# A change to a kernel

A Trainium2 kernel in raw Bass for eight cores. Each change is traced through the code before it is run; then its result is given, and at the end why.

## The inputs

From the reference program:

~~~python
D_MODEL = 1024
BATCH = 1
SEQ = 1024
DEPTH = 2
CHUNK = 64
HEAD_DIM = 64
A_HEADS = 8
A_LEFT_CHUNKS = 8
A_MAX_REL = 256
B_Q_HEADS = 8
B_KV_HEADS = 2
B_GROUP = B_Q_HEADS // B_KV_HEADS
B_WINDOW = 128
B_LEFT_CHUNKS = B_WINDOW // CHUNK - 1
ROPE_THETA = 10000.0
RMS_EPS = 1e-6
WIDTH_A = A_HEADS * HEAD_DIM
WIDTH_B = B_Q_HEADS * HEAD_DIM
KV_WIDTH_B = B_KV_HEADS * HEAD_DIM
SPLITS = (WIDTH_A, WIDTH_A, WIDTH_A, WIDTH_A, WIDTH_B, KV_WIDTH_B, KV_WIDTH_B, WIDTH_B, D_MODEL, D_MODEL)
D_IN = sum(SPLITS)
kernel_name = "hybrid_chunked_relbias_swa_sink_gated_merge"
_drawn_inputs = setup_inputs
def setup_inputs(seed: int = 0) -> dict:
    key = jax.random.key(seed)
    ks = jax.random.split(key, 10)
    x = jax.random.normal(ks[0], (BATCH, SEQ, D_MODEL), jnp.float32)
    offsets = jax.random.randint(ks[1], (BATCH,), 0, 100000, dtype=jnp.int32)
    positions = offsets[:, None] + jnp.arange(SEQ, dtype=jnp.int32)[None, :]
    norm_g = 1.0 + 0.05 * jax.random.normal(ks[2], (DEPTH, D_MODEL), jnp.float32)
    w_in = jax.random.normal(ks[3], (DEPTH, D_MODEL, D_IN), jnp.float32) * D_MODEL ** -0.5
    rel_bias = 0.5 * jax.random.normal(ks[4], (DEPTH, A_HEADS, 2 * A_MAX_REL + 1), jnp.float32)
    sinks = 0.5 * jax.random.normal(ks[5], (DEPTH, B_Q_HEADS), jnp.float32)
    w_a_out = jax.random.normal(ks[6], (DEPTH, WIDTH_A, D_MODEL), jnp.float32) * WIDTH_A ** -0.5
    w_b_out = jax.random.normal(ks[7], (DEPTH, WIDTH_B, D_MODEL), jnp.float32) * WIDTH_B ** -0.5
    w_out = jax.random.normal(ks[8], (DEPTH, D_MODEL, D_MODEL), jnp.float32) * D_MODEL ** -0.5
    final_g = 1.0 + 0.05 * jax.random.normal(ks[9], (D_MODEL,), jnp.float32)
    return {"x": x, "positions": positions, "norm_g": norm_g, "w_in": w_in,
            "rel_bias": rel_bias, "sinks": sinks, "w_a_out": w_a_out,
            "w_b_out": w_b_out, "w_out": w_out, "final_g": final_g}
def setup_inputs(seed=0):
    import zlib
    import numpy as np
    out = dict(_drawn_inputs(seed))
    spreads = {}
    factors = {'norm_g': 6.359, 'sinks': 8.0}
    for name, (base, spread) in spreads.items():
        noise = np.random.default_rng([zlib.crc32(name.encode()), seed]).standard_normal(out[name].shape)
        drawn = base * np.exp(spread * noise) if base else spread * noise
        out[name] = __import__('jax').numpy.asarray(drawn.astype(out[name].dtype))
    for name, factor in factors.items():
        out[name] = (out[name] * factor).astype(out[name].dtype)
    return out
~~~

## The kernel

This version passes the check below. Parts that the changes do not touch are left out, as marked.

~~~python
from collections import namedtuple
from contextlib import ExitStack
import concourse.bass as bass
import numpy as np
from concourse import mybir
F32 = mybir.dt.float32
F32R = mybir.dt.float32r
I32 = mybir.dt.int32
ACT = mybir.ActivationFunctionType
ALU = mybir.AluOpType
CORES = 8
P = 128
DEPTH = 2
# ... lines 14 to 16 left out
HD = 64
HEADS = 8
# ... lines 19 to 23 left out
HALF = HD // 2
# ... lines 25 to 29 left out
KC = D // P
ST = SEQ // P
# ... lines 32 to 38 left out
NA = 3
NB = 5 * P
HT = ([3, 4, 5, 6, 7, 0, 1, 2], [3, 4, 5, 6, 7])
HT0 = (0, len(HT[0]))
ROOTS = [(0, [3], 1), (0, [4], 2), (0, [5], 3), (0, [6, 7], 5), (0, [0, 1, 2], 8),
         (1, [3, 4, 5], 26), (1, [6, 7], 28), (2, [7], 32)]
ROOT1 = 5
SW = (LEFT["A"] + 1) * P
TW = 2 * A_MAX_REL + 1
EXT = SW + P - 1
TAB_STEPS = 17
# ... lines 50 to 53 left out
def plan_units():
    units = []
# ... lines 56 to 66 left out
OF_LAYER = [[t for t in UNITS if t.l == l] for l in range(DEPTH)]
# ... lines 68 to 74 left out
BLOCKS = [[("vA", 0), ("vA", 1), ("kA", 0), ("qA", 0), ("kA", 1), ("qA", 1), ("kA", 2), ("qA", 2), ("vA", 2), ("vA", 3),
# ... lines 76 to 82 left out
NW = len(BLOCKS[0])
W = {(l, *b): l * NW + i for l in range(DEPTH) for i, b in enumerate(BLOCKS[l])}
def block_id(n):
    kind, i = BLOCKS[n // NW][n % NW]
# ... lines 87 to 102 left out
PIECES, PN = [], {}
def add_piece(l, kind, a, b, blocks, tiles):
    PN[l, kind, a, b] = len(PIECES)
    PIECES.append(Piece(len(PIECES), l, kind, a, b, [W[(l, *x)] for x in blocks], tiles))
    return len(PIECES) - 1
def v_pieces(l, half, tiles):
    return [add_piece(l, "V", half, t, [("vA", 2 * half), ("vA", 2 * half + 1)], [t]) for t in tiles]
def k_pieces(l, p, parts=None):
    return [add_piece(l, "K", p, i, [("kA", p)], [None]) for i in parts or range(3 if l == 0 else 2)]
def q_pieces(p):
    return [add_piece(0, "Q", p, i, [("qA", p)], [None]) for i in range(2)]
def kv_pieces(l):
    return [add_piece(l, "KV", 0, a, [("kB", 0), ("vB", 0)], [a, a + 1]) for a in KBT[l][::2]]
def qb_pieces(l, half):
    tiles = ([3, 4], [5, 6], [7]) if l == 0 else ([7],)
    return [add_piece(l, "QB", half, i, [("qB", 2 * half), ("qB", 2 * half + 1)], ts) for i, ts in enumerate(tiles)]
def z_pieces(l):
    if l == 0:
        return [add_piece(0, "Z", b, i, [("zA", b) if b < 4 else ("zB", b - 4)], [None]) for b in range(8) for i in range(2)]
# ... lines 122 to 143 stand in the diff
V_FIRST[1] = [n for t in HT[1] for half in range(2) for n in v_pieces(1, half, [t])]
QA = [add_piece(1, "QA", half, 0, [("qA", 2 * half), ("qA", 2 * half + 1)], [7]) for half in range(2)]
spread(1, QA, -2, -2)
spread(1, k_pieces(1, 0), -1, -1)
spread(1, k_pieces(1, 1), 0, 0)
spread(1, kv_pieces(1), 1, 1)
spread(1, qb_pieces(1, 0), 2, 2)
spread(1, k_pieces(1, 2), 2, 2)
spread(1, k_pieces(1, 3), 3, 3)
spread(1, qb_pieces(1, 1), 4, 4)
Z2 = z_pieces(1)
G2 = [add_piece(1, "G2", br, c, [("gAgB"[2 * br:2 * br + 2], 2 * c), ("gAgB"[2 * br:2 * br + 2], 2 * c + 1)], [7])
      for br in range(2) for c in range(4)]
for i, n in enumerate(Z2 + G2):
    spread(1, [n], 5 + i, 5 + i)
STAGED = ("KV", "QB", "QA", "Z2")
STEP0 = (-2, -2)
LAG_T, LAG_V, LAG_Y = 2, 3, 4
# ... lines 162 to 164 left out
    for s, some in FILL[l].items():
# ... lines 166 to 168 left out
OUT_AT, latest = {}, [-99, -99]
for x in PIECES:
    if x.n in ENDS:
        latest[x.l] = OUT_AT[x.n] = max(latest[x.l], ENDS[x.n] + (x.kind in STAGED))
def rank(kinds):
    no, out = 0, {}
    for x in PIECES:
        if x.kind in kinds:
# ... lines 177 to 179 left out
OUT_NO = rank(("V", "K", "Q", "KV", "QB", "QA", "Z"))
STAGE_NO, ROPE_NO = rank(STAGED), rank(("KV", "QB"))
KV_NO, G2_NO, Z2_NO = rank(("KV",)), rank(("G2",)), rank(("Z2",))
def staged_at(l, s):
# ... lines 184 to 189 stand in the diff
        LAST_PIECE[n] = x.n
for l in range(DEPTH):
    for s in sorted(FILL[l], reverse=True):
        for n, c, _ in FILL[l][s]:
            if c == 0:
                for w in PIECES[n].blocks:
# ... lines 196 to 202 left out
BEFORE1 = W[1, "kA", 1]
for n in range(BEFORE1, LATE1):
    SPLIT_AT[1].setdefault(max(FIRST_USE[n] - 2, -2), []).append(n)
EARLY = 6
# ... lines 207 to 218 left out
O_UNITS = ([(c, t) for c in range(4) for t in ([3, 4, 5], [6, 7])], [(c, [7]) for c in range(4)])
# ... lines 220 to 227 left out
def build(nc, x, positions, norm_g, weights, rel_bias, sinks, final_g, rope_freq, pad, out):
    ctx = ExitStack()
    with ctx:
        base = (nc.sbuf_base + 1023) // 1024 * 1024 - 512
        def at(name, shape, dt, kb):
            return nc.alloc_sbuf_tensor_at(name, shape, dt, offset=base + int(kb * 1024))
        def sem(name):
            return ctx.enter_context(nc.semaphore(name))
        def wait(eng, s, value):
            if value > 0:
                eng.wait_ge(s, value)
        hTb = [at(f"hTb{i}", [P, KC, NB], F32R, 20 * i) for i in range(2)]
        hTa = [at(f"hTa{i}", [P, KC, NA * P], F32R, 40 + 12 * i) for i in range(2)]
# ... lines 241 to 250 left out
        ext = at("ext", [DEPTH * HEADS, EXT], F32, 141)
        norm_row = [at("norm_row0", [P, D], F32, 96), at("norm_row1", [P, D], F32, 182)]
        k_st = [[[at(f"k0{q}{u}", [P, SEQ], F32R, (128, 160)[q] + 4 * u) for u in range(2)] for q in range(2)],
                [[at(f"k1{q}{u}", [P, NB], F32R, 40 + 5 * q + 2.5 * u) for u in range(2)] for q in range(HP)]]
# ... lines 255 to 261 stand in the diff
        vb_st = [at("vb0", [P, 6, KV_HEADS, 3, HD], F32R, 52), at("vb1", [P, 2, KV_HEADS, 3, HD], F32R, 183.5)]
        pt = [at(f"pt{i}", [P, 5, 2, P], F32R, 102 + 5 * i) for i in range(2)]
        ptb = [at(f"ptb{i}", [P, 2, 2, 2, P], F32R, 102 + 5 * i) for i in range(2)]
# ... lines 265 to 272 stand in the diff
        yg = [[at("yg_hi", [P, KC, NB], F32R, 136), at("yg_lo", [P, KC, NB], F32R, 156)],
              None]
# ... lines 275 to 286 left out
        cos_t = at("cos_t", [P, ST, HALF], F32, 203)
        sin_t = at("sin_t", [P, ST, HALF], F32, 204)
# ... lines 289 to 300 left out
        ang = at("ang", [P, 2, ST * HALF], F32, 96)
# ... lines 302 to 304 left out
        acc = ctx.enter_context(nc.psum_tensor("acc", [P, 8, 512], F32))
        ext_dram = nc.dram_tensor("ext_dram", [DEPTH * HEADS, EXT + 1], F32, kind="Internal").ap()
# ... lines 307 to 314 left out
        (table_in, rope_in, sinks_in, norm_in, pad_in, gain_in, out_s, ext_ready, ext_out, ident_s, tab, tab_act, no_sq,
         masks_set, bias_set, hi_act, hi_pool, lo_pool, lo_dve, sq_done, ms_in, ms_done, rt_done, rs_done,
         xs_done, ht_ps, ht_hi, ht_lo, pj_done, pj_hi, pj_out, rope_m, rope_o, rt_ps, vb_hi, z2_tanh, z2_out, g2_out,
         qk_done, sk_done, mx_done, ex_done, ri_done, pr_done, tr_done, ph_done, pl_done, av_done, y_half, y_mid, y_done,
         zy_done, yg_h, yg_l, g_done, sig_done, yo_done, mm_done, mt_ps, mg_h, mg_l, o_done, x_new, fin_y) = [
             sem(n) for n in (
                 "table_in rope_in sinks_in norm_in pad_in gain_in out_s ext_ready ext_out ident_s tab tab_act no_sq "
                 "masks_set bias_set hi_act hi_pool lo_pool lo_dve sq_done ms_in ms_done rt_done rs_done "
                 "xs_done ht_ps ht_hi ht_lo pj_done pj_hi pj_out rope_m rope_o rt_ps vb_hi z2_tanh z2_out g2_out "
# ... lines 324 to 332 stand in the diff
            return sum(engine(a) == engine(n) for a in SPLIT_ORDER[:NTH[n] + 1])
        def hi_done(n):
# ... lines 335 to 349 left out
        def used(n):
# ... lines 351 to 353 left out
            kind, b = BLOCKS[l][i]
# ... lines 355 to 394 left out
                return y1[:, b, :]
            return ya[:, b, :] if b < HP else yb[:, b - HP, :]
# ... lines 397 to 403 stand in the diff
            if x.l == 1:
                return slice(320 * x.b, 320 * x.b + 320)
            return slice(0, NA * P) if x.b == 0 else slice(NA * P + 320 * (x.b - 1), NA * P + 320 * x.b)
# ... lines 407 to 427 left out
        def _(sp):
            x_v = x.rearrange("(m p) c -> p m c", p=P)
            def load(n):
                if FORMER[n] is not None:
                    sp.wait_ge(*used(FORMER[n]))
                elif n >= OUT1:
                    sp.wait_ge(av_done, OF_LAYER[1][FIRST_B[1]].g)
                elif n >= NW:
                    sp.wait_ge(o_done, len(O_UNITS[0]))
                    sp.wait_ge(ht_ps, HT0[1] + 2)
                elif n >= 18:
                    sp.wait_ge(av_done, OF_LAYER[0][FIRST_B[0]].g)
                s = slot(n)
                raw = w_raw[:, s] if s < SLOTS else wx_raw[:, s - SLOTS]
                sp.dma_start(raw, weights[n // NW, block_id(n)]).then_inc(w_in[slot(n)], 16)
            def load_x(l, t):
                sp.dma_start(x_tile(l, t), x_v[:, t, :]).then_inc((x_in, x_res)[l][t], 16)
            def load_bias(h):
                sp.wait_ge(bias_out[0 if h < BIAS_BUFS else 1 if h < HEADS else 2], 16)
                sp.dma_start(bias[h % BIAS_BUFS][:, :], bias_dram[h]).then_inc(bias_in[h % BIAS_BUFS], 16)
            def bias_rows(i, first, end):
                src = bass.AP(ext_dram.tensor, first * (EXT + 1) + P - 1, [[EXT + 1, end - first], [-1, P], [1, SW]])
                sp.dma_start(bias_dram[first:end], src).then_inc(bias_out[i], 16)
            load_x(0, HT[0][0])
            sp.dma_start(norm_row[0][:, :], norm_g[0:1].to_broadcast([P, D])).then_inc(norm_in, 16)
# ... lines 453 to 456 left out
            sp.dma_start(table[:, :], rel_bias.rearrange("l h r -> (l h) r")).then_inc(table_in, 16)
# ... lines 458 to 460 left out
            sp.dma_start(nsink, sinks.to_broadcast([P, DEPTH * HEADS])).then_inc(sinks_in, 16)
# ... lines 462 to 464 left out
            sp.dma_start(pad_f[:, :], pad.to_broadcast([P, SEQ])).then_inc(pad_in, 16)
            load_x(0, HT[0][7])
# ... lines 467 to 472 stand in the diff
                load(n)
            for h in range(BIAS_BUFS):
                load_bias(h)
            def steps(l):
                for s in range(STEP0[l], STEPS[l]):
                    for n in LOAD_AT[l].get(s, ()):
                        load(n)
                    if l == 0 and s == -1:
                        bias_rows(1, BIAS_BUFS, HEADS)
                    if l == 0 and s == 12:
                        bias_rows(2, HEADS, DEPTH * HEADS)
                    for h in range(l * HEADS + BIAS_BUFS, (l + 1) * HEADS):
                        former = last_of_head(h - BIAS_BUFS)
                        if former.i == s:
                            sp.wait_ge(mx_done, former.g + 1)
                            load_bias(h)
            steps(0)
            for n in range(LATE0, NW - 2):
                load(n)
                if n == LATE0 + 8:
                    sp.wait_ge(yg_l, 2 * HP)
                    sp.dma_start(norm_row[1][:, :], norm_g[1:2].to_broadcast([P, D])).then_inc(norm_in, 16)
            sp.wait_ge(yo_done, 2 * KC)
            for t in QT[0]:
                load_x(1, t)
            sp.wait_ge(mg_l, KC)
# ... lines 499 to 503 left out
            sp.wait_ge(qk_done, END[1])
            sp.dma_start(g_row[:, :], final_g.to_broadcast([P, D])).then_inc(gain_in, 16)
            for n in range(OUT1 + 4, 2 * NW):
                load(n)
            for half in range(2):
                sp.wait_ge(fin_y, half + 1)
                cols = slice(half * D // 2, (half + 1) * D // 2)
                sp.dma_start(out[:, cols], y_fin[:, cols]).then_inc(out_s, 16)
            sp.wait_ge(out_s, 32)
        @block.gpsimd
        def _(pool):
# ... lines 515 to 520 left out
            def split_hi(n):
                if hi_engine(n) == "pool":
                    raw, hi, _ = w_parts(n)
                    pool.wait_ge(*landed(n))
                    pool.tensor_scalar(hi, raw, 1.0, 1.0, ALU.mult, ALU.mult).then_inc(hi_pool, 1)
            def split_lo(n):
                if lo_engine(n) == "pool":
                    raw, hi, lo = w_parts(n)
                    pool.wait_ge(*hi_done(n))
                    pool.tensor_tensor(lo, raw, hi.bitcast(F32), ALU.subtract).then_inc(lo_pool, 1)
            def split(n):
                split_hi(n)
                split_lo(n)
            n_masks = [0]
            def step(ins):
# ... lines 536 to 547 left out
            def padding():
                pool.wait_ge(pad_in, 16)
                step(pool.tensor_scalar(pad_bc[:, :], pad_f[:, :], 1.0, 1.0, ALU.mult, ALU.mult))
                for i, m in enumerate(QT[0]):
                    step(pool.tensor_scalar(mask_b[0:CHUNK, i, CHUNK:P], pad_bc[0:CHUNK, m * P - CHUNK:m * P].bitcast(F32),
                                            1.0, 1.0, ALU.mult, ALU.mult))
                assert n_masks[0] == MASK_STEPS
# ... lines 555 to 565 left out
            def probs(t):
# ... lines 567 to 571 left out
                    return
                for u in range(2):
                    s = s_pair(t)[:, u, 0:2 * P]
# ... lines 575 to 588 stand in the diff
                    for t in units[FIRST_B[l]:]:
                        if t.i == s + 1:
                            sinks_of(t)
                    if l == 1:
                        for n in SPLIT_AT[l].get(s, ()):
                            split(n)
                    if 0 <= s < len(units):
                        probs(units[s])
# ... lines 597 to 599 left out
                    if l == 0:
                        for n in SPLIT_AT[l].get(s, ()):
                            split(n)
            steps(0)
# ... lines 604 to 611 left out
        def _(pe):
# ... lines 613 to 616 left out
            def h_transposes(l, i):
                pe.wait_ge(xs_done, HT0[l] + i + 1)
# ... lines 619 to 627 left out
            def bank_free(n):
# ... lines 629 to 633 left out
                elif m in OUT_NO:
                    pe.wait_ge(pj_out, OUT_NO[m])
# ... lines 636 to 639 left out
            def piece(n, first, end):
# ... lines 641 to 657 left out
                if end == KC * len(x.tiles):
                    mm.then_inc(pj_done, 1)
            def turn(n):
                x = PIECES[n]
                pe.wait_ge(rope_o, STAGE_NO[n])
                wide = P if x.kind == "KV" else 2 * P
                for cb in range(wide // P):
                    for j in range(len(x.tiles)):
                        mm = pe.transpose(turned(n)[:, cb, j * P:j * P + P],
                                          rc[x.l][:, j * wide + cb * P:j * wide + cb * P + P], ident[:, :])
                mm.then_inc(rt_ps, 1)
            def qk(t):
# ... lines 670 to 674 left out
                if t.which == "A":
                    if t.m == QT[t.l][0] and t.u == 0:
                        pe.wait_ge(pj_out, OUT_NO[PN[0, "Q", t.p, 1]] if t.l == 0 else
                                   max(OUT_NO[PN[1, "QA", t.p // 2, 0]], OUT_NO[PN[1, "K", t.p, 1]]))
                    wait(pe, mx_done, t.g)
# ... lines 680 to 695 left out
                if t.m == QT[t.l][0] and t.p % 2 == 0:
                    half = t.p // 2
                    last = PN[t.l, "QB", half, 2 if t.l == 0 else 0]
                    pe.wait_ge(pj_out, max(OUT_NO[last], OUT_NO[PN[t.l, "KV", 0, 6]]))
                wait(pe, mx_done, t.g if t.i == FIRST_B[t.l] else t.g - 1)
# ... lines 701 to 708 left out
            def tr(t):
                pe.wait_ge(pr_done, t.g + 1)
                for i, (first, k) in enumerate(parts_of(t)):
                    g = GROUP0[t.g] + i
                    wait(pe, pl_done, g - 1)
# ... lines 714 to 723 left out
            def av(t):
                pe.wait_ge(pl_done, GROUP0[t.g + 1])
                wait(pe, y_done, t.g)
                if t.which == "A":
                    pe.wait_ge(pj_out, max(OUT_NO[v_piece(t, m)] for m in t.keys))
# ... lines 729 to 739 left out
            def steps(l):
                units = OF_LAYER[l]
# ... lines 742 to 751 stand in the diff
                        av(units[s - LAG_V])
            def gates_and_branches():
                pe.wait_ge(mx_done, END[0])
                pe.wait_ge(pl_done, GROUP0[END[0]])
                pe.wait_ge(pj_out, max(v for n, v in OUT_NO.items() if PIECES[n].l == 0))
                for i in range(KC):
                    for br, name in enumerate(("gA", "gB")):
                        n = W[0, name, i]
                        pe.wait_ge(*split_done(n))
                        wait(pe, sig_done, 2 * (i - 1) + br + 1)
# ... lines 762 to 771 left out
                    for br in range(2):
                        wait(pe, mm_done, 3 * (i - 1) + br + 1)
# ... lines 774 to 818 left out
            pe.wait_ge(g2_out, len(G2))
# ... lines 820 to 856 left out
        def _(act):
            copy = ACT.Copy
            n_squares = [0]
            def squares(l, t, c0, cols, part):
                wait(act, sq_done, n_squares[0] - 1)
# ... lines 862 to 864 left out
            def root(i):
                l, tiles, _ = ROOTS[i]
# ... lines 867 to 869 left out
            def split_hi(n):
                if hi_engine(n) == "act":
                    raw, hi, _ = w_parts(n)
                    act.wait_ge(*landed(n))
                    act.activation(hi, raw, copy).then_inc(hi_act, 1)
# ... lines 875 to 878 left out
            def evac_hi(n):
                x, ps = PIECES[n], bank(n)
                if x.kind in STAGED:
                    act.wait_ge(rt_ps, STAGE_NO[n])
# ... lines 883 to 889 stand in the diff
                    src = ps[:, 0:256].rearrange("p (j u c) -> p j u c", j=2, u=2)
                    ins = act.activation(v_tile(x.l, x.a, x.tiles[0])[:, :, 0:4:3, :], src, copy)
                elif x.kind == "K":
# ... lines 893 to 897 left out
                elif x.kind == "Q":
                    if x.a == 0:
                        act.wait_ge(ext_out, 16)
# ... lines 901 to 924 left out
                else:
                    b, half = x.a, x.b
# ... lines 927 to 930 left out
                    ins = act.activation(z_act[b % 2][:, 320 * half:320 * half + 320], ps[:, 0:320], ACT.Tanh, scale=0.5)
                ins.then_inc(pj_hi, 1)
            def z2_out_of(n):
                f = PIECES[n].a
                act.wait_ge(rt_ps, STAGE_NO[n])
                act.activation(z_row[:, 2 * f:2 * f + 2, :], turned(n)[:, :, 0:P], copy, scale=0.5).then_inc(z2_out, 1)
            def g2_out_of(n):
                x = PIECES[n]
                act.wait_ge(pj_done, n + 1)
                act.activation(gate_row[x.a][:, 2 * x.b:2 * x.b + 2, :],
                               bank(n)[:, 0:256].rearrange("p (k s) -> p k s", k=2), ACT.Tanh, scale=0.5).then_inc(g2_out, 1)
# ... lines 942 to 948 stand in the diff
                elif x.kind == "Z2":
                    act.wait_ge(pj_done, n + 1)
                    act.wait_ge(rt_ps, STAGE_NO[n] - 1)
                    act.activation(rc[1][:, :], bank(n)[:, 0:256], ACT.Tanh, scale=0.5).then_inc(z2_tanh, 1)
# ... lines 953 to 964 left out
            def p_hi(t):
                wait(act, av_done, t.g - 1)
                for i, (first, k) in enumerate(parts_of(t)):
                    g = GROUP0[t.g] + i
                    act.wait_ge(tr_done, g + 1)
                    if t.which == "A":
                        dst, src = pt[t.g % 2][:, first:first + k, 0, :], tr_bank(g)[:, 0:k * P].rearrange("p (n c) -> p n c", c=P)
# ... lines 972 to 983 left out
            def steps(l):
                units = OF_LAYER[l]
# ... lines 986 to 1009 stand in the diff
                    act.wait_ge(x_in[HT[0][i]], 16)
# ... lines 1011 to 1025 stand in the diff
            for b in range(2 * HP):
                gated_hi(b)
            for i in range(KC):
                for br in range(2):
                    act.wait_ge(g_done, 2 * i + br + 1)
                    wait(act, mm_done, 3 * (i - 1) + (1 if br == 0 else 3))
# ... lines 1032 to 1035 left out
            for f, (c, tiles) in enumerate(O_UNITS[0]):
                act.wait_ge(x_new, f + 1)
                for t in tiles:
# ... lines 1039 to 1066 left out
        def _(dve):
# ... lines 1068 to 1070 left out
            def angle_step(i):
                if i == 0:
                    dve.wait_ge(rope_in, 32)
                    dve.wait_ge(xs_done, len(HT[0]))
                    ins = dve.tensor_copy(pos_f[:, :], pos_i[:, :])
                elif i == 1:
                    ins = dve.tensor_tensor(a0.rearrange("p (m c) -> p m c", m=ST),
                                            pos_f[:, :].unsqueeze(2).to_broadcast([P, ST, HALF]),
                                            freq[:, :].unsqueeze(1).to_broadcast([P, ST, HALF]), ALU.mult)
                elif i == 2:
                    ins = dve.tensor_scalar(tn, a0, 1 / (2 * np.pi), None, ALU.mult)
                elif i == 3:
                    ins = dve.tensor_copy(tn_i, tn)
                elif i == 4:
                    ins = dve.tensor_copy(tn, tn_i)
                elif i < 9:
                    ins = dve.scalar_tensor_tensor(out=a0, in0=tn, scalar=-PI2[i - 5], in1=a0, op0=ALU.mult, op1=ALU.add)
                elif i == 13:
                    ins = dve.tensor_scalar(a1, a0, np.pi / 2, None, ALU.add)
                elif i == 16:
                    ins = dve.tensor_scalar(ang[:, :, :], ang[:, :, :], 3.1415925, -3.1415925, ALU.min, ALU.max)
                else:
                    a = a1 if i > 13 else a0
                    limit, beyond = (-np.pi, ALU.is_lt) if i in (11, 12) else (np.pi, ALU.is_gt)
                    if i in (9, 11, 14):
                        ins = dve.tensor_scalar(wrap[:, :], a, limit, -2 * limit, beyond, ALU.mult)
                    else:
                        ins = dve.tensor_tensor(a, a, wrap[:, :], ALU.add)
                ins.then_inc(tab, 1)
            def bias_rows():
                dve.wait_ge(table_in, 16)
                far = SW - CHUNK * 2 + P - 1 - A_MAX_REL
                dve.tensor_scalar(ext[:, 0:far], table[:, TW - 1:TW].to_broadcast([DEPTH * HEADS, far]),
                                  1 / SCALE, None, ALU.mult).then_inc(ext_ready, 1)
                dve.tensor_scalar(ext[:, far:EXT], table[:, TW - 1:TW - 1 - (EXT - far):-1], 1 / SCALE, None,
                                  ALU.mult).then_inc(ext_ready, 1)
            def inverse_root(i):
                l, tiles, sq = ROOTS[i]
                at_ = slice(tiles[0], tiles[-1] + 1)
                ms, y, t = ssq[:, l, at_], rstd[:, l, at_], rsq[:, l, at_]
                dve.wait_ge(sq_done, sq)
# ... lines 1112 to 1123 left out
            def over_rms(l, i):
                t = HT[l][i]
                dst = xs7[:, :] if l == 1 and t == QT[1][0] else x_tile(l, t)
                dve.scalar_tensor_tensor(out=dst, in0=x_tile(l, t), scalar=rstd[:, l, t:t + 1], in1=norm_row[l][:, :],
                                         op0=ALU.mult, op1=ALU.mult).then_inc(xs_done, 1)
            def h_lo(l, i):
                hi, lo = h_rows(HT[l][i])
# ... lines 1131 to 1133 left out
            def split_lo(n):
                if lo_engine(n) == "dve":
                    raw, hi, lo = w_parts(n)
                    dve.wait_ge(*hi_done(n))
                    dve.tensor_tensor(lo, raw, hi.bitcast(F32), ALU.subtract).then_inc(lo_dve, 1)
            def evac_lo(n):
                x, ps = PIECES[n], bank(n)
                dve.wait_ge(pj_hi, OUT_NO[n])
                if x.kind == "V":
                    v = v_tile(x.l, x.a, x.tiles[0])
                    ins = dve.tensor_tensor(v[:, :, 1:3, :], ps[:, 0:256].rearrange("p (j u c) -> p j u c", j=2, u=2),
                                            v[:, :, 0:4:3, :].bitcast(F32), ALU.subtract)
                elif x.kind == "K":
                    cols = k_cols(x)
                    for u in range(2):
                        k = k_buffer(x)[u]
                        ins = dve.tensor_tensor(k[rows_of(1 - u), cols], ps[rows_of(u), 0:cols.stop - cols.start],
                                                k[rows_of(u), cols].bitcast(F32), ALU.subtract)
                elif x.kind == "Q":
                    cols = slice(320 * x.b, 320 * x.b + 320)
                    for u in range(2):
                        q, src = q_st[0][x.a % 2][u], ps[rows_of(u), 0:320]
                        hi = q[rows_of(u), 0, cols].bitcast(F32)
                        dve.tensor_tensor(q[rows_of(u), 1, cols], src, hi, ALU.subtract)
                        ins = dve.tensor_tensor(q[rows_of(1 - u), 0, cols], src, hi, ALU.subtract)
                elif x.kind == "KV":
                    w = len(x.tiles) * P
                    cols = slice((x.tiles[0] - KBT[x.l][0]) * P, (x.tiles[0] - KBT[x.l][0]) * P + w)
                    for u in range(2):
                        src, hi = ps[rows_of(u), 0:w], kb_st[x.l][rows_of(u), u, u, cols].bitcast(F32)
                        dve.tensor_tensor(kb_st[x.l][rows_of(u), u, 1 - u, cols], src, hi, ALU.subtract)
                        ins = dve.tensor_tensor(kb_st[x.l][rows_of(1 - u), u, u, cols], src, hi, ALU.subtract)
                elif x.kind == "QB":
                    w = len(x.tiles) * P
                    c0 = (x.tiles[0] - QT[x.l][0]) * P
                    for u in range(2):
                        q = qb_st[x.l][x.a]
                        ins = dve.tensor_tensor(q[rows_of(1 - u), u:4:2, c0:c0 + w], turned(n)[rows_of(u), :, 0:w],
                                                q[rows_of(u), u:4:2, c0:c0 + w].bitcast(F32), ALU.subtract)
                elif x.kind == "QA":
                    for u in range(2):
                        h, src = slice(4 * x.a + u, 4 * x.a + 4, 2), turned(n)[rows_of(u), :, 0:P]
                        hi = q1_st[rows_of(u), h, 0, :].bitcast(F32)
                        dve.tensor_tensor(q1_st[rows_of(u), h, 1, :], src, hi, ALU.subtract)
                        ins = dve.tensor_tensor(q1_st[rows_of(1 - u), h, 0, :], src, hi, ALU.subtract)
                else:
                    z = z_act[x.a % 2][:, 320 * x.b:320 * x.b + 320]
                    ins = dve.scalar_tensor_tensor(out=z, in0=z, scalar=1.0, in1=ps[:, 0:320], op0=ALU.add, op1=ALU.mult)
                ins.then_inc(pj_out, 1)
            def rope(n):
                x = PIECES[n]
                nt, wide, t0 = len(x.tiles), 4 if x.kind == "KV" else 8, x.tiles[0]
                ps = bank(n).rearrange("p (m g c) -> p m g c", m=2, c=HALF)[:, 0:nt, 0:wide, :]
                dve.wait_ge(pj_done, n + 1)
                wait(dve, rt_ps, STAGE_NO[n] - 1)
                both = [v[x.l][:, 0:nt * wide * HALF] for v in (rc, rs)]
                for dst, tb in zip(both, (cos_t, sin_t)):
                    dve.tensor_tensor(dst.rearrange("p (m g c) -> p m g c", m=nt, c=HALF), ps,
                                      tb[:, t0:t0 + nt, :].unsqueeze(2).to_broadcast([P, nt, wide, HALF]),
                                      ALU.mult).then_inc(rope_m, 1)
                if x.kind == "KV":
                    dve.wait_ge(vb_hi, KV_NO[n])
                    v = vb_st[x.l][:, t0 - KBT[x.l][0]:t0 - KBT[x.l][0] + 2]
                    src = bank(n).rearrange("p (m i c) -> p m i c", m=2, c=HD)[:, :, 2:4, :]
                    for i in (0, 2):
                        dve.tensor_tensor(v[:, :, :, i, :], src, v[:, :, :, 1, :].bitcast(F32), ALU.subtract)
                dve.wait_ge(rope_m, 2 * ROPE_NO[n])
                c4, s4 = [v.rearrange("p (g t c) -> p g t c", t=2, c=HALF) for v in both]
                dve.tensor_tensor(c4[:, :, 0, :], c4[:, :, 0, :], s4[:, :, 1, :], ALU.subtract)
                dve.tensor_tensor(c4[:, :, 1, :], c4[:, :, 1, :], s4[:, :, 0, :], ALU.add).then_inc(rope_o, 1)
            def staged(n):
                x = PIECES[n]
                if x.kind in ("KV", "QB"):
                    rope(n)
                elif x.kind == "QA":
                    dve.wait_ge(pj_done, n + 1)
                    dve.wait_ge(rt_ps, STAGE_NO[n] - 1)
                    dve.tensor_copy(rc[1][:, :], bank(n)[:, 0:256]).then_inc(rope_o, 1)
                else:
                    dve.wait_ge(z2_tanh, Z2_NO[n])
                    dve.scalar_tensor_tensor(out=rc[1][:, :], in0=rc[1][:, :], scalar=1.0, in1=bank(n)[:, 0:256],
                                             op0=ALU.add, op1=ALU.mult).then_inc(rope_o, 1)
# ... lines 1216 to 1235 left out
            def recips(t):
                i = t.g % 8
                heads = slice(0, 1 if t.which == "A" else 2)
                dve.wait_ge(ex_done, t.g + 1)
                dve.reciprocal(rinv[:, i, heads], esum[:, i, heads]).then_inc(ri_done, 1)
            def p_lo(t):
                for i, (first, k) in enumerate(parts_of(t)):
                    g = GROUP0[t.g] + i
                    dve.wait_ge(ph_done, g + 1)
                    if t.which == "A":
                        hi, lo = [pt[t.g % 2][:, first:first + k, part, :] for part in range(2)]
                        src = tr_bank(g)[:, 0:k * P].rearrange("p (n c) -> p n c", c=P)
                    else:
                        hi, lo = [ptb[t.g % 2][:, :, part, :, :] for part in range(2)]
                        src = tr_bank(g).rearrange("p (j u c) -> p j u c", j=2, u=2)
                    dve.tensor_tensor(lo, src, hi.bitcast(F32), ALU.subtract).then_inc(pl_done, 1)
            def y_add(t, part):
                if part == 0:
                    dve.wait_ge(y_half, t.g + 1)
                else:
                    dve.wait_ge(y_mid, t.g + 1)
                for u in [t.u] if t.which == "A" else range(2):
                    c0 = (0 if t.which == "A" else 256 * u) + P * part
                    y = y_place(t, u)
                    ins = dve.tensor_tensor(y, acc[rows_of(u), 4, c0:c0 + P], y, ALU.add)
                ins.then_inc((y_mid, y_done)[part], 1)
            def gating(l, b):
                which, p = "AB"[b // HP], b % HP
                if l == 0:
                    dve.wait_ge(pj_out, OUT_NO[PN[0, "Z", b, 1]])
# ... lines 1266 to 1270 left out
            def gated_lo(b):
                hi, lo = [v[:, b, :] for v in yg[0]]
                dve.wait_ge(yg_h, b + 1)
                dve.scalar_tensor_tensor(out=lo, in0=y_block(0, b), scalar=0.5, in1=hi.bitcast(F32),
                                         op0=ALU.mult, op1=ALU.subtract).then_inc(yg_l, 1)
# ... lines 1276 to 1313 stand in the diff
            over_rms(0, 3)
            for i in range(2, len(HT[0])):
                h_lo(0, i)
                if i == 3:
                    inverse_root(4)
# ... lines 1319 to 1327 stand in the diff
                gated_lo(b)
            for i in range(KC):
                m = merged[i % 2][:, :]
                for br in range(2):
                    dve.wait_ge(sig_done, 2 * i + br + 1)
                    dve.wait_ge(yo_done, 2 * i + br + 1)
                    if br == 0:
                        wait(dve, mg_h, i - 1)
# ... lines 1336 to 1342 left out
            def residual(f):
                c, tiles = O_UNITS[0][f]
# ... lines 1345 to 1374 left out
            dve.wait_ge(g2_out, len(G2))
# ... lines 1376 to 1426 left out
~~~

## The check

Each version is built for the chip and then run in the instruction-level simulator with its race detector on. The run must end, and the outputs must be finite and agree with the reference within bounds. A version can fail by a data race, a semaphore race, a deadlock, NaN or inf, wrong values, a read of memory that it has not written, or a refusal by the build. The simulator fills memory that was never written with NaN and refuses most reads of bytes that still belong to an earlier tile.

## Change 1, to the kernel above

~~~diff
--- before.py
+++ after.py
@@ -122,22 +122,22 @@
     return [add_piece(1, "Z2", f, 0, [("zA", 2 * f), ("zA", 2 * f + 1)] if f < 2 else
                       [("zB", 2 * f - 4), ("zB", 2 * f - 3)], [7]) for f in range(4)]
 FILL = [{}, {}]
-def spread(l, pieces, first, last):
+def spread(l, pieces, first, last, ahead=0):
     chunks = [(n, c) for n in pieces for c in range(KC * len(PIECES[n].tiles))]
-    steps = last - first + 1
-    for s in range(steps):
-        some = chunks[len(chunks) * s // steps:len(chunks) * (s + 1) // steps]
+    steps, rest = last - first + 1, len(chunks) - ahead
+    for s in range(-1 if ahead else 0, steps):
+        some = chunks[:ahead] if s < 0 else chunks[ahead + rest * s // steps:ahead + rest * (s + 1) // steps]
         for n in sorted({n for n, _ in some}):
             of = [c for m, c in some if m == n]
             FILL[l].setdefault(first + s, []).append((n, of[0], of[-1] + 1))
 V_FIRST = [v_pieces(0, 0, HT[0]), None]
 spread(0, k_pieces(0, 0), -2, -2)
 spread(0, q_pieces(0), -1, -1)
-spread(0, k_pieces(0, 1) + q_pieces(1), 0, 9)
-spread(0, k_pieces(0, 2) + q_pieces(2), 10, 19)
-spread(0, v_pieces(0, 1, [0, 1, 2]), 20, 22)
-spread(0, v_pieces(0, 1, [3, 4]), 23, 23)
-spread(0, v_pieces(0, 1, [5, 6]) + k_pieces(0, 3, [0]) + v_pieces(0, 1, [7]) + k_pieces(0, 3, [1, 2]) + q_pieces(3), 24, 29)
+spread(0, k_pieces(0, 1) + q_pieces(1), 0, 8, KC - 1)
+spread(0, k_pieces(0, 2) + q_pieces(2), 10, 18)
+spread(0, v_pieces(0, 1, [0, 1, 2, 3]), 20, 22)
+spread(0, v_pieces(0, 1, [4, 5]) + k_pieces(0, 3, [0]) + v_pieces(0, 1, [6]) + k_pieces(0, 3, [1]) + v_pieces(0, 1, [7]) +
+       k_pieces(0, 3, [2]) + q_pieces(3), 23, 28)
 spread(0, kv_pieces(0) + qb_pieces(0, 0), 30, 37)
 spread(0, qb_pieces(0, 1), 40, 44)
 spread(0, z_pieces(0), 45, 61)
@@ -184,6 +184,9 @@
     return [x.n for x in PIECES if x.l == l and x.kind in STAGED and ENDS.get(x.n) == s]
 def out_at(l, s):
     return [x.n for x in PIECES if x.l == l and OUT_AT.get(x.n) == s]
+def lo_at(l, s):
+    return [x.n for x in PIECES if x.l == l and x.n in OUT_NO and x.n in OUT_AT and
+            OUT_AT[x.n] + (l == 0 and OUT_AT[x.n] >= 0) == s]
 FIRST_USE, LAST_PIECE = {}, {}
 for x in PIECES:
     for n in x.blocks:
@@ -255,7 +258,7 @@
         q_st = [[[at(f"q0{q}{u}", [P, 2, NB], F32R, (136, 168)[q] + 5 * u) for u in range(2)] for q in range(2)]]
         q1_st = at("q1_st", [P, HEADS, 2, P], F32R, 144)
         v_st = [at("v_st0", [P, ST, 2, 4, HD], F32R, 80), at("v_st1", [P, NB // P, HP, 4, HD], F32R, 156)]
-        v_late = at("v_late", [P, NA, 2, 4, HD], F32R, 96)
+        v_late = [at(f"v_late{i}", [P, 2, 4, HD], F32R, (96, 98, 100, 156)[i]) for i in range(NA + 1)]
         qb_st = [[at(f"qb0{i}", [P, 4, NB], F32R, (136, 160)[i]) for i in range(2)],
                  [at(f"qb1{i}", [P, 4, P], F32R, 60 + 2 * i) for i in range(2)]]
         kb_st = [at("kb0", [P, KV_HEADS, 2, 6 * P], F32R, 40), at("kb1", [P, KV_HEADS, 2, 2 * P], F32R, 96)]
@@ -265,8 +268,8 @@
         s_buf = [[at(f"s0{i}", [P, SW], F32, 146 + 2.5 * i) for i in range(4)],
                  [at(f"s1{i}", [P, SW], F32, 176 + 2.5 * i) for i in range(3)]]
         bias = [at(f"bias{i}", [P, SW], F32, 188 + 2.5 * i) for i in range(BIAS_BUFS)]
-        rc = [at("rc0", [P, 512], F32, 156), at("rc1", [P, 256], F32, 100)]
-        rs = [at("rs0", [P, 512], F32, 158), at("rs1", [P, 256], F32, 186.5)]
+        rc = [at("rc0", [P, 512], F32, 80), at("rc1", [P, 256], F32, 100)]
+        rs = [at("rs0", [P, 512], F32, 82), at("rs1", [P, 256], F32, 186.5)]
         ya = at("ya", [P, HP, NB], F32, 178)
         yb = at("yb", [P, HP, NB], F32, 88)
         z_act = [at(f"z_act{i}", [P, NB], F32, 170 + 2.5 * i) for i in range(2)]
@@ -324,9 +327,9 @@
                  "qk_done sk_done mx_done ex_done ri_done pr_done tr_done ph_done pl_done av_done y_half y_mid y_done "
                  "zy_done yg_h yg_l g_done sig_done yo_done mm_done mt_ps mg_h mg_l o_done x_new fin_y").split()]
         def hi_engine(n):
-            return "act" if n == 1 or (n >= BEFORE1 - 4 and n % 2) else "pool"
+            return "act" if n <= 1 or (n >= BEFORE1 - 4 and n % 2) else "pool"
         def lo_engine(n):
-            return "dve" if n == 1 or (n >= BEFORE1 - 4 and n % 2) else "pool"
+            return "dve" if n <= 1 or (n >= BEFORE1 - 4 and n % 2) else "pool"
         SPLIT_ORDER = list(range(BEFORE1)) + [n for s in sorted(SPLIT_AT[1]) for n in SPLIT_AT[1][s]]
         NTH = {n: i for i, n in enumerate(SPLIT_ORDER)}
         def so_far(engine, n):
@@ -397,7 +400,7 @@
         def v_tile(l, half, t):
             if l == 1:
                 return v_st[1][:, t - NA, 2 * half:2 * half + 2]
-            return v_late[:, t] if half == 1 and t < NA else v_st[0][:, t]
+            return v_late[t] if half == 1 and t <= NA else v_st[0][:, t]
         def v_piece(t, m):
             return PN[t.l, "V", t.p // 2, m]
         def k_cols(x):
@@ -467,6 +470,8 @@
             sp.dma_start(freq[:, :], rope_freq.to_broadcast([P, HALF])).then_inc(rope_in, 16)
             with nc.allow_non_contiguous_dma(reason="a few KB"):
                 sp.dma_start(pos_i[:, :], positions.rearrange("(m p) -> p m", p=P)).then_inc(rope_in, 16)
+            sp.wait_ge(ext_ready, 2)
+            sp.dma_start(ext_dram[:, 0:EXT], ext[:, :]).then_inc(ext_out, 16)
             sp.wait_ge(ext_out, 16)
             bias_rows(0, 0, BIAS_BUFS)
             for n in range(4, EARLY):
@@ -575,14 +580,14 @@
                     ins = pool.tensor_scalar(s, s, rinv[:, i, u:u + 1], 1.0, ALU.mult, ALU.mult)
                 ins.then_inc(pr_done, 1)
             masks()
-            split(0)
+            padding()
+            pool.wait_ge(xs_done, 6)
             split(2)
             split(3)
-            padding()
+            for n in range(4, EARLY):
+                split(n)
             for h in range(BIAS_BUFS):
                 corners(h)
-            for n in range(4, EARLY):
-                split(n)
             def steps(l):
                 units = OF_LAYER[l]
                 for s in range(STEP0[l], STEPS[l]):
@@ -742,10 +747,14 @@
                 for s in range(STEP0[l], STEPS[l]):
                     if 0 <= s < len(units):
                         qk(units[s])
-                    for n in staged_at(l, s - 1):
-                        turn(n)
+                    if l == 1:
+                        for n in staged_at(l, s - 1):
+                            turn(n)
                     for n, first, end in FILL[l].get(s, ()):
                         piece(n, first, end)
+                    if l == 0:
+                        for n in staged_at(l, s - 1):
+                            turn(n)
                     if 0 <= s - LAG_T < len(units):
                         tr(units[s - LAG_T])
                     if 0 <= s - LAG_V < len(units):
@@ -883,7 +892,7 @@
                 else:
                     act.wait_ge(pj_done, n + 1)
                 if x.kind == "V":
-                    if x.l == 0 and x.a == 1 and x.tiles[0] < NA:
+                    if x.l == 0 and x.a == 1 and x.tiles[0] <= NA:
                         act.wait_ge(tab_act, 2)
                     elif x.l == 0 and x.a == 1:
                         act.wait_ge(av_done, last_of_pair(0, "A", 1).g + 1)
@@ -942,7 +951,7 @@
             def staged_hi(n):
                 x = PIECES[n]
                 if x.kind == "KV":
-                    act.wait_ge(rope_m, 2 * ROPE_NO[n])
+                    act.wait_ge(pj_done, n + 1)
                     t0 = x.tiles[0] - KBT[x.l][0]
                     src = bank(n).rearrange("p (m i c) -> p m i c", m=2, c=HD)[:, :, 2:4, :]
                     act.activation(vb_st[x.l][:, t0:t0 + 2, :, 1, :], src, copy).then_inc(vb_hi, 1)
@@ -986,24 +995,26 @@
                 for s in range(STEP0[l], STEPS[l]):
                     if 0 <= s < len(units):
                         exps(units[s])
-                    for n in out_at(l, s):
-                        {"Z2": z2_out_of, "G2": g2_out_of}.get(PIECES[n].kind, evac_hi)(n)
-                    for n in staged_at(l, s):
-                        staged_hi(n)
+                    if l == 1:
+                        for n in out_at(l, s):
+                            {"Z2": z2_out_of, "G2": g2_out_of}.get(PIECES[n].kind, evac_hi)(n)
+                        for n in staged_at(l, s):
+                            staged_hi(n)
                     if 0 <= s - LAG_T < len(units):
                         p_hi(units[s - LAG_T])
                     if 0 <= s - LAG_V < len(units):
                         y_out(units[s - LAG_V])
-                    if l == 0 and s == TAB_STEPS:
-                        act.wait_ge(tab, TAB_STEPS)
-                        act.activation(sin_t[:, :, :].rearrange("p m c -> p (m c)"), ang[:, 0, :], ACT.Sin).then_inc(tab_act, 1)
-                        act.activation(cos_t[:, :, :].rearrange("p m c -> p (m c)"), ang[:, 1, :], ACT.Sin).then_inc(tab_act, 1)
+                    if l == 0:
+                        for n in out_at(l, s):
+                            evac_hi(n)
+                        for n in staged_at(l, s):
+                            staged_hi(n)
                     for n in SPLIT_AT[l].get(s, ()):
                         split_hi(n)
             act.wait_ge(no_sq, 1)
             act.activation(warm[:, 1:2], warm[:, 0:1], ACT.Sqrt)
-            for step, i in (("sq", 0), ("root", 0), ("w", 1), ("hi", 0), ("sq", 1), ("root", 1), ("sq", 2), ("root", 2),
-                            ("ext", 0), ("hi", 1), ("v", 0), ("sq", 3), ("sq", 4), ("root", 3), ("hi", 2), ("sq", 5),
+            for step, i in (("sq", 0), ("root", 0), ("w", 0), ("w", 1), ("hi", 0), ("sq", 1), ("root", 1), ("sq", 2),
+                            ("root", 2), ("hi", 1), ("v", 0), ("sq", 3), ("sq", 4), ("root", 3), ("hi", 2), ("sq", 5),
                             ("v", 1), ("sq", 6), ("hi", 3), ("sq", 7), ("root", 4), ("v", 2), ("hi", 4), ("v", 3),
                             ("hi", 5), ("v", 4), ("hi", 6), ("v", 5), ("hi", 7), ("v", 6), ("v", 7)):
                 if step == "sq":
@@ -1011,15 +1022,15 @@
                     squares(0, HT[0][i], 0, D, 0)
                 elif step == "root":
                     root(i)
-                elif step == "ext":
-                    act.wait_ge(ext_ready, 2)
-                    act.dma_start(ext_dram[:, 0:EXT], ext[:, :]).then_inc(ext_out, 16)
                 elif step == "w":
                     split_hi(i)
                 elif step == "hi":
                     h_hi(0, i)
                 else:
                     evac_hi(V_FIRST[0][i])
+            act.wait_ge(tab, TAB_STEPS)
+            act.activation(sin_t[:, :, :].rearrange("p m c -> p (m c)"), ang[:, 0, :], ACT.Sin).then_inc(tab_act, 1)
+            act.activation(cos_t[:, :, :].rearrange("p m c -> p (m c)"), ang[:, 1, :], ACT.Sin).then_inc(tab_act, 1)
             act.activation(warm[:, 1:2], warm[:, 0:1], ACT.Exp)
             steps(0)
             act.wait_ge(y_done, END[0])
@@ -1276,38 +1287,34 @@
             def steps(l):
                 units = OF_LAYER[l]
                 for s in range(STEP0[l], STEPS[l]):
+                    if 0 <= s - LAG_Y < len(units):
+                        y_add(units[s - LAG_Y], 0)
+                        y_add(units[s - LAG_Y], 1)
                     if 0 <= s < len(units):
                         maxes(units[s])
-                    old = 0 <= s - LAG_Y < len(units)
-                    if old:
-                        y_add(units[s - LAG_Y], 0)
-                    if 0 <= s < len(units):
+                        if l == 1:
+                            recips(units[s])
+                    for n in lo_at(l, s):
+                        evac_lo(n)
+                    for n in staged_at(l, s - (l == 0)):
+                        staged(n)
+                    if l == 0 and 0 <= s < len(units):
                         recips(units[s])
-                    if old:
-                        y_add(units[s - LAG_Y], 1)
-                    for n in out_at(l, s):
-                        if n in OUT_NO:
-                            evac_lo(n)
-                    for n in staged_at(l, s):
-                        staged(n)
                     if 0 <= s - LAG_T < len(units):
                         p_lo(units[s - LAG_T])
                     for b in GATE_AT[l].get(s, ()):
                         gating(l, b)
-                    if l == 0 and 0 <= s < TAB_STEPS:
-                        wait(dve, tab, s)
-                        angle_step(s)
                     for n in SPLIT_AT[l].get(s, ()):
                         split_lo(n)
             inverse_root(0)
             dve.wait_ge(norm_in, 16)
             over_rms(0, 0)
+            split_lo(0)
             split_lo(1)
             h_lo(0, 0)
             for i in (1, 2):
                 inverse_root(i)
                 over_rms(0, i)
-            bias_rows()
             h_lo(0, 1)
             evac_lo(V_FIRST[0][0])
             inverse_root(3)
@@ -1319,9 +1326,14 @@
                 evac_lo(V_FIRST[0][i - 1])
                 if i + 2 < len(HT[0]):
                     over_rms(0, i + 2)
+                if i == 5:
+                    bias_rows()
             evac_lo(V_FIRST[0][-1])
             dve.wait_ge(sinks_in, 16)
             dve.tensor_scalar(nsink, nsink, -1.0, None, ALU.mult)
+            for i in range(TAB_STEPS):
+                wait(dve, tab, i)
+                angle_step(i)
             steps(0)
             dve.wait_ge(zy_done, 2 * HP)
             for b in range(2 * HP):
~~~

### Trace

1. Hunks in order.
 - `spread` gains `ahead`; layer 0 fill steps change.
 - `lo_at` puts layer 0 `evac_lo` one step later for steps >= 0.
 - `v_late` becomes four 2 KiB tiles at 96, 98, 100, 156; `rc0`/`rs0` move to 80/82.
 - Block 0 is split by ACT and DVE; V tile 3 of half 1 goes to `v_late[3]`.
 - SP takes over the `ext_dram` store; Pool start-up is reordered and gains `xs_done` 6.
 - PE `turn` follows the pieces in layer 0.
 - The V evacuation wait covers tile 3.
 - KV `staged_hi` waits `pj_done`, no longer `rope_m`.
 - ACT evacuations move, and Sin precedes `steps(0)`.
 - DVE step order changes; `bias_rows` and the angle steps move.

2. `spread` with ahead 7: K(0,1) and Q(1) hold 5 x 8 = 40 chunks. Step -1 takes chunks 0..6, step 0 takes 33/9 = 3, and step 8 ends the list. Could step -1 deadlock, holding two Q pieces and a K start? `lo_at` adds `OUT_AT >= 0`, so at step -1 nothing is delayed and DVE frees Q without waiting for a later `qk`. Closed.

3. Middle fills. V tiles 0..3: 32 chunks at 10, 11, 11; step 22 ends tiles 2 and 3. Then 72 chunks over 23..28, 12 each: step 23 has V4 whole and half V5, step 24 the rest of V5 and K0, step 28 half Q0 and Q1. Does any piece need a bank whose `evac_lo` comes only in the next step? Even supposing two banks, each start needs a piece that ended a step earlier. Its `evac_lo` is in the same DVE step after `maxes(s)`, and PE issued `qk(s)` before the piece. The bank count is in lines left out.

4. Consumers of later evacuations. Unit 10 needs Q(1): end 8, low part at 9. Unit 20: 18, 19. Unit 30: 28, 29. `av` of unit 20 at step 23 needs V3, low at DVE step 23 after `maxes(23)`. Unit 21 at step 24 needs V4, whose low part is at 24; unit 24 at step 27 needs V7, at 27. Each precedes its need in issue order without a cycle.

5. V addresses: one tile is 2*4*64*4 = 2048 bytes. `v_late[3]` is 156..158; the `s0` buffers end at 156, `k01` buffers begin at 160, and old `rc0` has left. `yg_lo` at 156 is written after the A units. Its first write waits `tab_act` 2, hence `tab` 17, hence `xs_done` 8. `v_tile` and the ACT wait both use `<= NA`. Tiles 4..7 keep `av_done` 20, issued at PE step 22. Closed for the printed tiles.

6. `rc0` at 80..82 and `rs0` at 82..84 lie over `v_st0` tiles 0 and 1. Half 0 is last read by unit 19, step 22; half 1 puts tiles 0..3 elsewhere. KV starts at step 30, and DVE has passed `y_half` for later units. Both writes are therefore behind the reads.

7. Start-up. SP waits `ext_ready` 2, given by DVE after i = 5. DVE there needs x tiles and blocks 0 and 1, which neither Pool nor blocks 4 and 5 supply. The Q evacuation waits `ext_out` 16, protecting 141..144 against `q_st` at 136..146. Pool waits `xs_done` 6 after the masks; blocks 0 and 1 no longer depend on Pool. `so_far` counts by the same `n <= 1` rule, and ACT runs w 0 before w 1, DVE low 0 before low 1. No cycle.

8. Angle steps keep `wait(dve, tab, i)`, values 0..16; ACT waits 17 before both Sins. `rope_in` DMAs are issued before the new SP wait. The table order holds, though tile places in omitted lines are unseen.

9. `turn` after pieces: KV and QB give 88 chunks, 11 a step. KV0 ends at 31, KV1 at 32. DVE ropes KV0 at step 32 and KV1 at 33, where `rt_ps` 1 comes from PE step 32. KV0's `rope_o` follows from `qk(32)`, not from `turn`. No cycle there.

10. KV `staged_hi`. Formerly ACT waited `rope_m, 2 * ROPE_NO[n]`, so both DVE products had finished reading `bank(n)`. Now it waits only `pj_done, n + 1` and then reads `bank(n)` columns for `vb_st`. DVE `rope(n)` waits `pj_done, n + 1` and `rt_ps`, reads `ps` from the same bank twice, and only afterwards does `dve.wait_ge(vb_hi, KV_NO[n])`. Does anything separate the reads?

11. Layer 0: ACT does it in step s, DVE in s+1. For KV0 ACT is at step 31 and DVE at 32. Before the rope DVE passes `y_add(28)`, fed by `y_out(28)`, which precedes `staged_hi` on ACT in step 31. `maxes(32)` depends on PE `qk`, and `recips(32)` has moved after the rope. An earlier `evac_lo` waits a `pj_hi` that also precedes this `staged_hi`. Nothing printed waits for this ACT read, so program distance alone separates them.

12. Layer 1: `staged_hi` and `staged` run in the same step s. DVE `recips(s)` waits `ex_done`, reached on ACT just before its evacuations; both engines then need the same `pj_done`. The wait is removed for both layers, so ScalarE and VectorE can read one bank over all 128 partitions together. The Trainium skill, PSUM page, says any two engines on one bank and quadrant collide, reads against reads included, even at disjoint columns. `vb_hi` comes too late for the two products, and of DVE's reads of the bank protects only the subtraction.

13. Weighing: fill order, moved tiles, start-up and table waits hold on the printed lines. The unordered ACT and DVE reads of the KV bank are the one fault found, first open at KV0 and tightest in layer 1. Values would stay right if the simulator did not count read against read, which leaves some chance of a pass. The forecast is a PSUM bank conflict.

Verdict before the run: it fails with a data race (chance of passing: 35 in 100).

### Result

The version failed with a data race.

~~~text
PsumBankConflict: PSUM bank conflict (core 0): DVE READ(acc) and the earlier Activation READ(acc) both use PSUM bank 5, partitions 0-31, and nothing orders them: the earlier instruction is Activation instruction #215 and engine DVE is only synchronized with Activation instructions through #214.
Prior Instruction I-7816 : ACT Activation wait:S[pj_done]>=37 out=[dt.float32r@vb0_98_set+64:[[2304, 128], [192, 4], [1, 64]]] in=[dt.float32@acc_set+2688:[[4096, 128], [256, 2], [1, 128]], 0, 1, 0] func=ActivationFunctionType.Copy  update:S[vb_hi]++1
Current Instruction I-9258 : DVE TensorTensor wait:S[pj_done]>=37 out=[dt.float32@rc0_114_set:[[512, 128], [1, 256]]] in=[dt.float32@acc_set+2560:[[4096, 128], [256, 2], [1, 128]], dt.float32@cos_t_137_set+64:[[256, 128], [32, 2], [0, 4], [1, 32]]] op=AluOpType.mult  update:S[rope_m]++1
~~~

## Trying a fix

Steps 10 to 12 found this. Both instructions carry pj_done>=37; the Activation read feeds vb0, the DVE TensorTensor writes rc0. The repair must order them. Moving the existing vb_hi wait before both products keeps the earlier ACT copy and covers both layers.

~~~diff
--- before.py
+++ after.py
@@ -1198,4 +1198,6 @@
                 dve.wait_ge(pj_done, n + 1)
                 wait(dve, rt_ps, STAGE_NO[n] - 1)
+                if x.kind == "KV":
+                    dve.wait_ge(vb_hi, KV_NO[n])
                 both = [v[x.l][:, 0:nt * wide * HALF] for v in (rc, rs)]
                 for dst, tb in zip(both, (cos_t, sin_t)):
@@ -1204,5 +1206,4 @@
                                       ALU.mult).then_inc(rope_m, 1)
                 if x.kind == "KV":
-                    dve.wait_ge(vb_hi, KV_NO[n])
                     v = vb_st[x.l][:, t0 - KBT[x.l][0]:t0 - KBT[x.l][0] + 2]
                     src = bank(n).rearrange("p (m i c) -> p m i c", m=2, c=HD)[:, :, 2:4, :]
~~~

Each KV bank is now read by ACT first, and all DVE reads follow vb_hi. The count stays the same. ACT no longer waits for rope_m, and DVE already needed vb_hi a few instructions later, so no new cycle arises. The remaining risk is a second fault, hidden by the first, in the later KV, QB or gating steps, whose bank and tile places are partly left out. The odds favour a pass. Chance of passing: 82 in 100.

The patched version passed the check.

The run confirms the moved `vb_hi` wait; the patched version was not run on a chip. The patch cures the fault: ACT's copy completes before DVE's two products, in both layers. The change stays whole. It gives up only DVE starting the products before that copy is done. The forecast's doubt about a hidden fault did not come true in the check.

## Why change 1 failed

The rule is on the PSUM page of the Trainium skill: two engines in one bank and quadrant collide, reads against reads and disjoint columns included. Before the change, ACT's wait for `rope_m, 2 * ROPE_NO[n]` put its copy after both products. In layer 0 the old place of `recips` would still have ordered the two through `ex_done`, but `recips` now follows the rope.

On a chip, overlapping reads would raise error 1004 and mostly return wrong data; whether they overlap there was not run.

The trace in hindsight. Steps 10 to 12 decided it, and the result bears out step 11 on KV0.

The recounts agree: 40 chunks with 7 ahead, 72 chunks at 12 a step, 88 at 11, and KV0 ending at step 31. Step 3 left the bank count open, and step 8 the table places in omitted lines. The patched version keeps the fill, address and start-up changes and passes, so those doubts are settled for the check, though no run tested those hunks alone. The layer 1 overlap in step 12 was not reported separately; the same repair covers it.

To carry over. When a wait that put one engine's PSUM read after another's is removed or replaced by a wait on the producer alone, check that some wait, direct or through a chain, still orders all the reads of the two engines, in either direction. Two readers of one bank and quadrant need an order even at disjoint columns.
